# A change to a kernel

A Trainium2 kernel in Tile. Each change is traced through the code before it is run; then its result is given, and at the end why.

## The inputs

From the reference program:

~~~python
D_MODEL = 1024
BATCH = 1
SEQ = 1024
DEPTH = 2
GRID_W = 64
CTX_LEN = 256
Q_BLOCK = 128
ROPE_THETA = 10000.0
EPS = 1e-6
N_MOD = 6
MLA_HEADS = 8
MLA_NOPE = 64
MLA_ROPE = 32
MLA_V = 64
MLA_Q_RANK = 384
MLA_KV_RANK = 256
POOL_WINDOWS = (2, 4, 8, 16)
POOL_WIDTH = 512
POOL_GROUP = POOL_WIDTH // len(POOL_WINDOWS)
MIX0_IN = MLA_Q_RANK + MLA_KV_RANK + MLA_ROPE + POOL_WIDTH
MIX0_OUT = MLA_HEADS * MLA_V + POOL_WIDTH
GQA_HEADS = 8
GQA_KV_HEADS = 2
GQA_HEAD_DIM = 128
GQA_GROUP = GQA_HEADS // GQA_KV_HEADS
GQA_Q_W = GQA_HEADS * GQA_HEAD_DIM
GQA_KV_W = GQA_KV_HEADS * GQA_HEAD_DIM
D_FF = 2816
CONV_W = 3
N_EVEN = (DEPTH + 1) // 2
N_ODD = DEPTH // 2
kernel_name = 'hybrid_mla_pool_gqa_convffn_dit'
_drawn_inputs = setup_inputs
def setup_inputs(seed: int = 0) -> dict:
    key = jax.random.key(seed)
    ks = iter(jax.random.split(key, 32))
    D = D_MODEL
    def normal(shape, scale=1.0):
        return jax.random.normal(next(ks), shape, jnp.float32) * scale
    def gain(shape):
        return 1.0 + 0.05 * normal(shape)
    return {
        'x': normal((BATCH, SEQ, D)),
        'c': normal((BATCH, D)),
        'ctx': normal((BATCH, CTX_LEN, D)),
        'c_ctx': normal((D,)),
        'w_mod': normal((DEPTH, D, N_MOD * D), D ** -0.5),
        'b_mod': normal((DEPTH, N_MOD * D), 0.02),
        'mix0_w_in': normal((N_EVEN, D, MIX0_IN), D ** -0.5),
        'mla_g_q': gain((N_EVEN, MLA_Q_RANK)),
        'mla_w_uq': normal((N_EVEN, MLA_Q_RANK, MLA_HEADS * (MLA_NOPE + MLA_ROPE)), MLA_Q_RANK ** -0.5),
        'mla_g_kv': gain((N_EVEN, MLA_KV_RANK)),
        'mla_w_uk': normal((N_EVEN, MLA_KV_RANK, MLA_HEADS * MLA_NOPE), MLA_KV_RANK ** -0.5),
        'mla_w_uv': normal((N_EVEN, MLA_KV_RANK, MLA_HEADS * MLA_V), MLA_KV_RANK ** -0.5),
        'pool_w': normal((N_EVEN, len(POOL_WINDOWS), POOL_GROUP, POOL_GROUP), POOL_GROUP ** -0.5),
        'pool_scale': gain((N_EVEN, POOL_WIDTH)),
        'mix0_w_out': normal((N_EVEN, MIX0_OUT, D), MIX0_OUT ** -0.5),
        'gqa_w_in': normal((N_ODD, D, GQA_Q_W + 2 * GQA_KV_W), D ** -0.5),
        'gqa_g_q': gain((N_ODD, GQA_HEAD_DIM)),
        'gqa_g_k': gain((N_ODD, GQA_HEAD_DIM)),
        'gqa_w_out': normal((N_ODD, GQA_Q_W, D), GQA_Q_W ** -0.5),
        'ffn_w_up': normal((DEPTH, D, 2 * D_FF), D ** -0.5),
        'ffn_conv_w': normal((DEPTH, CONV_W, D_FF), CONV_W ** -0.5),
        'ffn_conv_b': normal((DEPTH, D_FF), 0.02),
        'ffn_w_down': normal((DEPTH, D_FF, D), D_FF ** -0.5),
        'g_final': gain((D,)),
    }
def setup_inputs(seed=0):
    import zlib
    import numpy as np
    out = dict(_drawn_inputs(seed))
    spreads = {}
    factors = {'ctx': 3.414,
     'mla_g_q': 8.0,
     'mla_g_kv': 5.288,
     'gqa_g_q': 8.0,
     'gqa_g_k': 8.0,
     'ffn_conv_b': 5.111}
    for name, (base, spread) in spreads.items():
        noise = np.random.default_rng([zlib.crc32(name.encode()), seed]).standard_normal(out[name].shape)
        drawn = base * np.exp(spread * noise) if base else spread * noise
        out[name] = __import__('jax').numpy.asarray(drawn.astype(out[name].dtype))
    for name, factor in factors.items():
        out[name] = (out[name] * factor).astype(out[name].dtype)
    return out
~~~

## The kernel

This version passes the check below. Parts that the changes do not touch are left out, as marked.

~~~python
import numpy as np
import concourse.bass as bass
import concourse.tile as tile
from concourse import mybir
F32 = mybir.dt.float32
F32R = mybir.dt.float32r
BF16 = mybir.dt.bfloat16
AF = mybir.ActivationFunctionType
ALU = mybir.AluOpType
AX = mybir.AxisListType
PSUM = bass.MemoryType.PSUM
D = 1024
# ... lines 13 to 20 left out
LAG = 2
LATE = 2
NV = 5
ENGINES = {mybir.EngineType.PE, mybir.EngineType.DVE, mybir.EngineType.Activation, mybir.EngineType.Pool}
CH = {0: (0, 512), 1: (512, 512), 2: (1024, 256)}
KV, Q = (4, 5), (6, 7, 8)
PADL, PADC, PADW = 8, 8 + 1024 + 8, 1024 + 256 + 24
GQ, GKV, PSC, G1Q, G1K, GFIN, NCOL = 0, 3, 5, 9, 10, 11, 19
def f32(ap):
    return ap.bitcast(F32)
def backbone(tc, a):
    nc = tc.nc
    V, S, P, PE, dma = nc.vector, nc.scalar, nc.gpsimd, nc.tensor, nc.sync
    live = []
    def pool(name, bufs, side, space=None):
        kw = {} if space is None else {"space": space}
        if space is None:
            kw["side"] = side
        cm = tc.tile_pool(name=name, bufs=bufs, reuse_waits="tile", **kw)
        p = cm.__enter__()
        live.append(cm)
        def close():
            live.remove(cm)
            cm.__exit__(None, None, None)
        return p, close
    def mm3(out, pairs, first=True, last=True):
        n = 3 * len(pairs)
        i = 0
        for (wh, wl), (xh, xl) in pairs:
            for w, x in ((wh, xh), (wh, xl), (wl, xh)):
                PE.matmul(out, w, x, start=first and i == 0, stop=last and i == n - 1)
                i += 1
    cpool, _ = pool("const", 1, "left")
    ident = cpool.tile([128, 128], F32, name="ident")
    cols = cpool.tile([128, NCOL], F32, name="cols")
    bmod = cpool.tile([128, 2, 48], F32, name="bmod")
    convw = cpool.tile([128, 2, 4, NF], F32, name="convw")
    ones = cpool.tile([128, 128], F32R, name="ones")
    sel = cpool.tile([128, 240], F32R, name="sel")
    epst = cpool.tile([128, 1], F32, name="epst")
    mods = [cpool.tile([128, 48, 2], F32, name=f"mod{l}") for l in (0, 1)]
    mod = {(l, w): mods[l][:, :, w] for l in (0, 1) for w in (0, 1)}
    V.memset(f32(ones), 1.0)
    V.memset(f32(sel), 0.0)
    V.memset(f32(sel[:, 112:128]), 1.0)
    V.memset(epst, EPS)
    wpool, _ = pool("w", 1, "left")
    def wload(src, n=1024, p=None, tag="w", bufs=2, halves=True):
        p = p or wpool
        raw = wpool.tile([128, 1024], F32, name="raw", tag="raw", bufs=2)
        dma.dma_start(raw[:, :n], src)
        def split(act=False, later=False):
            hi, lo = [p.tile([128, 1024], F32R, name=f"w{z}", tag=tag + z if halves else tag, bufs=bufs) for z in "hl"]
            def low(eng=V):
                eng.tensor_sub(lo[:, :n], raw[:, :n], f32(hi[:, :n]))
                return hi, lo
            if act:
                S.copy(hi[:, :n], raw[:, :n])
            else:
                P.tensor_scalar(out=hi[:, :n], in0=raw[:, :n], scalar1=1.0, scalar2=0.0, op0=ALU.mult, op1=ALU.add)
            return low if later else low()
        return split
    def wsplit(src, n=1024, **kw):
        return wload(src, n, **kw)()
    def wk(w, k, m0=0, m1=128):
# ... lines 86 to 96 stand in the diff
    def newton(v, ss, n, width, tmp, dst):
        S.activation(v, ss, AF.Identity, scale=1.0 / width, bias=epst[:, 0:1])
        ln = tmp("y", n)
        S.activation(ln, v, AF.Ln)
        S.activation(dst, ln, AF.Exp, scale=-0.5)
        def rest():
            V.tensor_mul(ln, dst, dst)
            V.scalar_tensor_tensor(out=v, in0=ln, scalar=-0.5, in1=v, op0=ALU.mult, op1=ALU.mult)
            V.scalar_tensor_tensor(out=dst, in0=v, scalar=1.5, in1=dst, op0=ALU.add, op1=ALU.mult)
        return rest
    def add_squares(xs, n, tmp, eng=None, acc=None):
        for j, x in enumerate(xs):
            if acc is None:
                acc = tmp("x", n)
                S.activation(acc, x, AF.Square)
            else:
                sq = tmp("y", n)
                S.activation(sq, x, AF.Square)
                (eng or (V if j >= len(xs) - 2 else P)).tensor_add(acc, acc, sq)
        return acc
    def squares(xs, n, tmp, eng=None, acc=None):
        acc = add_squares(xs, n, tmp, eng, acc)
        hi, lo = tmp.pair(n)
        S.copy(hi, acc)
        V.tensor_sub(lo, acc, f32(hi))
        return acc, hi, lo
    def total(sq, n, psb):
        _, hi, lo = sq
        bank = psb("ss")[:, :n]
        PE.matmul(bank, ones, hi, start=True, stop=False)
        PE.matmul(bank, ones, lo, start=False, stop=True)
        return bank
    def rms_of(sq, n, width, tmp, psb, dst):
        newton(sq[0], total(sq, n, psb), n, width, tmp, dst)()
    def rms(xs, n, width, tmp, psb, dst):
        rms_of(squares(xs, n, tmp), n, width, tmp, psb, dst)
    def norm(xs, n, tmp, psb):
        r = tmp("r", n)
        rms(xs, n, D, tmp, psb, r)
        return r
    def modulate(xs, r, n, m, first, tmp, dsts):
        for k, (x, dst) in enumerate(zip(xs, dsts)):
            for f in modulate1(k, x, r, n, m, first, tmp, dst):
                f()
    def modulate1(k, x, r, n, m, first, tmp, dst, pool=True):
        even = k % 2 == 0 or not pool
        hi, lo = dst
        sh = m[:, first * 8 + k : first * 8 + k + 1]
        sc = m[:, first * 8 + 8 + k : first * 8 + 9 + k]
        t = []
        def scale():
            t.append(tmp("y" if k % 2 == 0 else "z", n))
            if even:
                V.scalar_tensor_tensor(out=t[0], in0=x, scalar=sc, in1=r, op0=ALU.mult, op1=ALU.mult)
            else:
                P.tensor_mul(t[0], x, r)
                P.tensor_scalar(out=t[0], in0=t[0], scalar1=sc, scalar2=sh, op0=ALU.mult, op1=ALU.add)
        def high():
            if even:
                S.activation(hi, t[0], AF.Identity, bias=sh)
            else:
                S.copy(hi, t[0])
        def low():
            if even:
                V.scalar_tensor_tensor(out=lo, in0=t[0], scalar=sh, in1=f32(hi), op0=ALU.add, op1=ALU.subtract)
# ... lines 162 to 175 left out
    def load_silc(tile_of):
        sil = []
        for w in (0, 1):
            sil.append(tile_of(f"silc{w}"))
# ... lines 180 to 209 left out
        if (mt, c) not in raws:
# ... lines 211 to 236 left out
    def psb(name="b"):
        return ps.tile([128, 512], F32, name=name, tag="b", bufs=8)
    xp, close_xp = pool("xin", 1, "right")
    tmp = Tmp(xp, x=2, y=2, z=2, hi=2, lo=2, r=2, mrow=1)
    xin, H = {}, {}
    win = {}
    order = [4, 5, 6, 7, 8, 9, 3, 2, 1, 0]
    def getw(i, **kw):
        if i < len(order) and order[i] not in win:
            win[order[i]] = wload(a["win0"][order[i]], **kw)
    def split(mt):
        if mt in win and callable(win[mt]):
            win[mt] = win[mt](mt not in (4, 5, 6))
    prows = {}
    def evac(mt, c, b):
# ... lines 252 to 260 left out
        elif mt < 9:
# ... lines 262 to 264 left out
    def mm_part(mt, c):
        b = psb()[:, : CH[c][1]]
        mm3(b, [(wk(win[mt], k), H[c][k]) for k in range(8)])
# ... lines 268 to 270 left out
    def load_x(c):
        c0, n = CH[c]
        xin[c] = []
        for k in range(8):
            if k % 2 == 0:
# ... lines 276 to 278 left out
                elif c == 0 or k < 4:
                    t2 = row(k // 2 % 2, name="xin")
            if c == 1 and k > 3:
                xin[c].append(hp.tile([128, 512], F32, name="xin", tag="h", bufs=40))
                dma.dma_start(xin[c][k], a["xl"][k, :, c0 : c0 + n])
                continue
# ... lines 285 to 287 left out
            xin[c].append(t)
    def load_mod(n, half):
        res = []
        for k in range(8):
            res.append(hp.tile([128, 512], F32, name="wn", tag="h", bufs=40))
            dma.dma_start(res[-1], a["wmodn"][n, half, k])
        return res
    def mod_rows(ws):
        b = psb("mod")[:2]
# ... lines 297 to 301 left out
    def mod_turn(n, half, t, one):
        b = psb("turn")
# ... lines 304 to 339 left out
    getw(0)
    getw(1)
    g01, g11 = load_mod(0, 1), load_mod(1, 1)
    sq = squares(xin[0], 512, tmp, V)
    t0 = mod_rows(g00)
    r = tmp("r", 512)
    rms_of(sq, 512, D, tmp, psb, r)
# ... lines 347 to 351 left out
    split(4)
    split(5)
    getw(2, p=xp, tag="w", bufs=1)
# ... lines 355 to 358 left out
    def parts(mts, c, ks, banks):
        for k in ks:
            for mt in mts:
                if mt not in banks:
                    banks[mt] = psb()[:, : CH[c][1]]
                mm3(banks[mt], [(wk(win[mt], k), H[c][k])], first=k == 0, last=k == 7)
# ... lines 365 to 371 left out
    split(6)
# ... lines 373 to 375 left out
    ss2 = total(sq2, 256, psb)
    r2, r1 = tmp("r", 256), tmp("r", 512)
    rest2 = newton(sq2[0], ss2, 256, D, tmp, r2)
# ... lines 379 to 385 left out
    ss1 = total(sq1, 512, psb)
    scaled(2, r2)
    rest1 = newton(sq1[0], ss1, 512, D, tmp, r1)
# ... lines 389 to 399 left out
    tp, close_tp = pool("ta", 1, "right")
    tmp = Tmp(tp, x=3, y=2, hi=2, lo=2, r=1)
    edge = tp.tile([128, 4, 16], F32, name="edge")
    dma.dma_start(edge, a["edge"])
    rt = tp.tile([128, 2, NLAT], F32, name="rt")
# ... lines 405 to 408 left out
    jobs = [(0, n, k) for n in (2, 3) for k in range(8)]
    ph = tp.tile([128, 512], F32R, name="ph")
    pl = tp.tile([128, 512], F32R, name="pl")
    class LowRank:
        def __init__(self, mts, width, gcol, c):
            self.mts, self.width, self.gcol, self.c, self.n = mts, width, gcol, c, CH[c][1]
            self.xs = [raw_of(mt, c) for mt in mts]
            self.sq = squares(self.xs, self.n, tmp, V)
        def sum(self):
            self.ss = total(self.sq, self.n, psb)
        def root(self):
            self.r = tmp("r", self.n)
            self.rest = newton(self.sq[0], self.ss, self.n, self.width, tmp, self.r)
        def apply(self):
            self.rest()
# ... lines 424 to 429 left out
    def rope_eo(e, o, c, dst, rows, keep, eng=P):
        c0, n = CH[c]
        if c < 2:
            cs, sn = rt[:rows, 0, c0 : c0 + n], rt[:rows, 1, c0 : c0 + n]
            res = []
            for x, y, op in ((e, o, ALU.subtract), (o, e, ALU.add)):
# ... lines 436 to 439 left out
                res.append(r)
        else:
            res = [e, o]
        def rest():
            ps = [[t[:rows] for t in tmp.pair(n)] for _ in res]
            for r, (hi, _) in zip(res, ps):
                S.copy(hi, r)
            for i, (r, (hi, lo)) in enumerate(zip(res, ps)):
                V.tensor_sub(lo, r, f32(hi))
                dma.dma_start(dst(i, 0), f32(hi[:keep]))
                dma.dma_start(dst(i, 1), f32(lo[:keep]))
        return rest
    class PoolOut:
# ... lines 453 to 460 left out
        def product(self, c):
            self.b[c] = psb()[:, : CH[c][1]]
            mm3(self.b[c], [(wk((ph, pl), self.g), self.x[c])])
# ... lines 464 to 472 left out
    def qk(j, bank):
        res = []
        for x, (src, k0, nk) in enumerate(((Q, 0, 3), (KV, 3, 2))):
            for c in (2, 0, 1):
# ... lines 477 to 490 left out
                res.append(piece)
        return res
    def window(mt):
        prow = prows[mt]
        wd = WINDOWS[mt]
        cur, step = prow, 1
        while step < wd:
            h0 = 1 if step == 1 else step // 2
            nxt = row(1, name="psum")
            if step == 1:
                P.tensor_add(nxt[:, 1:PADW], prow[:, 0 : PADW - 1], prow[:, 1:PADW])
                lo_, hi_ = 1, PADW
            else:
                P.tensor_add(nxt[:, lo_ + h0 : hi_ - h0], cur[:, lo_ : hi_ - 2 * h0], cur[:, lo_ + 2 * h0 : hi_])
                lo_, hi_ = lo_ + h0, hi_ - h0
            cur, step = nxt, step * 2
        def rest():
            for s0, n in ((PADL, NLAT), (PADC, NCTX)):
                V.tensor_mul(cur[:, s0 : s0 + 8], cur[:, s0 : s0 + 8], edge[:, mt, 0:8])
                V.tensor_mul(cur[:, s0 + n - 8 : s0 + n], cur[:, s0 + n - 8 : s0 + n], edge[:, mt, 8:16])
                V.scalar_tensor_tensor(
                    out=prow[:, s0 : s0 + n], in0=cur[:, s0 : s0 + n], scalar=1.0 / wd, in1=prow[:, s0 : s0 + n],
                    op0=ALU.mult, op1=ALU.subtract,
                )
        return rest
    def mod_stream(n):
        b = [psb("mod")[:2] for _ in (0, 1)]
        def step(k):
            w = wpool.tile([128, 1024], F32, name="wn", tag="raw", bufs=2)
            dma.dma_start(w, a["wmodg"][n, k])
            for h in (0, 1):
                PE.matmul(b[h], scol[:, k, :], w[:, h * 512 : h * 512 + 512], start=k == 0, stop=k == 7)
        def end():
            for h in (0, 1):
                t = tmp("y", 512)[:2]
                S.copy(t, b[h])
                mod_turn(2 + n, h, t, 0.0)
        return [lambda k=k: step(k) for k in range(8)] + [end]
    jobs = [(0, 3, k) for k in range(8)]
    loaded = []
    def bg():
        if loaded:
            loaded.pop(0)()
        if jobs:
            j = jobs.pop(0)
            wm = mod_load(*j, tp)
            loaded.append(lambda: mod_cols(*j, (0, 1), wm))
    in_order = tc.manual_schedule(engines=ENGINES)
    in_order.__enter__()
    getw(3)
    split(7)
    getw(4)
# ... lines 543 to 548 left out
    split(8)
    k1 = LowRank(KV, 256, GKV, 1)
    b = mm_part(7, 2)
    getw(5)
# ... lines 553 to 561 left out
    praw = wpool.tile([128, 1024], F32, name="raw", tag="raw", bufs=2)
    dma.dma_start(praw[:, :512], a["pw"])
    part(8, 0)
    split(9)
# ... lines 566 to 570 left out
    getw(6)
# ... lines 572 to 583 left out
    split(3)
    q2.apply()
    q1.root()
    getw(7)
# ... lines 588 to 593 left out
    def steps(n=1):
        for _ in range(n):
            stream.pop(0)()
    fs = {}
    def eo(c):
        c0, n = CH[c]
        xs = [low[mt, c] for mt in Q]
        e, o = psb()[:, :n], psb()[:, :n]
# ... lines 602 to 607 left out
    split(2)
# ... lines 609 to 627 left out
    getw(8)
# ... lines 629 to 633 left out
    split(1)
# ... lines 635 to 640 left out
    getw(9)
# ... lines 642 to 645 left out
    po[3].product(0)
    po[3].parts(1)
    po[3].product(2)
# ... lines 649 to 652 left out
    split(0)
    po[3].product(1)
# ... lines 655 to 667 left out
    po[2].product(0)
    po[2].parts(1)
    po[2].product(2)
# ... lines 671 to 675 left out
    po[2].product(1)
    evac(0, 2, b)
    wv = wload(a["wuv"])
# ... lines 679 to 693 left out
    fill = qk(0, psb)
    fill.pop(0)()
    fill.pop(0)()
    wv = wv(True)
    po[1].product(0)
    po[1].parts(1)
    po[1].product(2)
    po[1].out(0)
    fill.pop(0)()
    po[1].product(1)
# ... lines 704 to 706 left out
    fill.pop(0)()
# ... lines 708 to 710 left out
    fill.pop(0)()
    po[0].product(0)
    po[0].parts(1)
    po[0].product(2)
    po[0].out(0)
    fill.pop(0)()
    po[0].product(1)
# ... lines 718 to 725 left out
    class Attn:
# ... lines 727 to 731 left out
        def slot(self, scores=None):
# ... lines 733 to 737 left out
            if self.exps and self.exps[0][0] < self.now:
                _, n, f = self.exps.pop(0)
                f()
                if n < 512 and self.exps and self.exps[0][0] < self.now and self.exps[0][1] < 512:
                    self.exps.pop(0)[2]()
            for f in todo:
                f()
            first = self.units.pop(0)[1]() if self.units and self.units[0][0]() else None
            if len(self.late) >= LATE or (first is None and self.late):
                self.late.pop(0)()
            if first:
                self.late.append(first)
            if self.fill:
                self.fill.pop(0)()
        def flush(self):
            while self.exps or self.early or self.units or self.late:
                self.slot()
        def stage(self, qat, kh, kl, q0, lat, sc, *weigh):
# ... lines 756 to 761 left out
            for pieces in plan:
                def scores(pieces=pieces):
                    t = self.bank()
                    todo = []
                    for n, (i, kc) in enumerate(pieces):
# ... lines 767 to 772 left out
                        todo.append(lambda r=rows[i], o=o, kc=kc: r.piece(o, kc))
# ... lines 774 to 776 left out
        class Row:
# ... lines 778 to 783 left out
            def piece(self, s, kc):
                mx, n, at = self.mx, self.n, self.at
                j = len(self.parts)
                self.parts.append((s, kc))
# ... lines 788 to 792 left out
                if isinstance(self.neg, float):
# ... lines 794 to 797 left out
                for j, (s, kc) in enumerate(parts):
                    at.exps.append((at.now, s.shape[-1], lambda s=s, kc=kc, j=j: self.exp(s, kc, j)))
            def exp(self, s, kc, j):
                if self.p is None:
# ... lines 802 to 804 left out
                if j == self.n - 1:
                    self.at.early.append(self.normalise)
# ... lines 807 to 813 left out
        def weigh(self, rows, kts, pv, done):
# ... lines 815 to 818 left out
            for u in range(0, n, 2):
                def first(u=u):
# ... lines 821 to 828 left out
                    def second():
                        if u == 0:
                            out.append(self.ps.tile([128, 256], F32, name="pv", tag="pv", bufs=1))
# ... lines 832 to 840 left out
                self.units.append((ready, first))
    def vpart(t, bank):
        t0 = t % 4 * 128
        b = bank()
        mm3(b, [(tuple(x[:, t0 : t0 + 128] for x in low[KV[k], t // 4]), tuple(x[:, k * 512 : k * 512 + 512] for x in wv)) for k in range(2)])
# ... lines 846 to 851 left out
    for t in range(NV):
        vpart(t, psb)
# ... lines 854 to 857 left out
    def prob():
        ring.append(ring.pop(0))
        return ring[-1][:, :T]
    at = Attn(ap, psS, lambda name: ap.tile([128, 512], F32R, name=name, tag=name, bufs=LATE + 1), prob)
# ... lines 862 to 865 left out
    for h in range(8):
# ... lines 867 to 872 left out
        elif j < 3:
# ... lines 874 to 876 left out
        def done(q0, last, i=i, j=j):
            def f(out):
                d0, s0 = i * 64, 64 - i * 64
                t = ap.tile([128, 256], F32, name="vo", tag="vo", bufs=1)
                S.copy(t, out)
                o = al[d0 : d0 + 64, q0 : q0 + 256]
                P.tensor_scalar(out=o, in0=t[s0 : s0 + 64, :], scalar1=1.0, scalar2=0.0, op0=ALU.mult, op1=ALU.add)
                P.tensor_add(o, o, t[d0 : d0 + 64, :])
                if last and i == 1 and j < 3:
                    dma.dma_start(d_al[j], al[:, :T])
# ... lines 887 to 915 left out
    def psb(name="b"):
        return ps.tile([128, 512], F32, name=name, tag="b", bufs=8)
    def project(ws, groups, ops, l, first, ks):
        jobs = [(g, mt) for g in range(len(groups)) for mt in range(8)]
        got = {0: first}
        def get(i):
            if i < len(jobs) and i not in got:
                got[i] = wsplit(ws[jobs[i][1]])
        for i, (g, mt) in enumerate(jobs):
            for q, c in enumerate(groups[g]):
                n = CH[c][1]
                b = psb()[:, :n]
# ... lines 928 to 935 left out
    for c in (0, 2, 1):
        c0, n = CH[c]
        A[c] = alloc_h(hp, c, HB)
        for k in range(8):
# ... lines 940 to 944 left out
            elif k < 4:
# ... lines 946 to 952 left out
    tmp = Tmp(np_, x=3, y=2, z=1, hi=1, lo=1)
    H = {}
    KS = (0, 2, 1, 4, 3, 6, 5, 7)
    class Norm:
# ... lines 957 to 959 left out
        def add(self, eng=None, tile_of=None):
# ... lines 961 to 964 left out
            else:
                sq = (tile_of or tmp)("y", self.n)
                S.activation(sq, x, AF.Square)
                (eng or (V if self.i > 5 else P)).tensor_add(self.acc, self.acc, sq)
            self.i += 1
        def split(self):
            self.sq = (self.acc,) + tmp.pair(self.n)
            S.copy(self.sq[1], self.acc)
            V.tensor_sub(self.sq[2], self.acc, f32(self.sq[1]))
        def total(self):
            self.ss = total(self.sq, self.n, psb)
        def root(self):
            self.r = tmp("r", self.n)
            self.rest = newton(self.acc, self.ss, self.n, D, tmp, self.r)
# ... lines 979 to 982 left out
        def mods(self, between=(), pool=True):
# ... lines 984 to 991 left out
            for f in plan:
                if f:
                    f()
                elif between:
                    between.pop(0)()
            for f in between:
                f()
    def normed(l, c, first):
        H[c] = alloc_h(hp, c, HB)
        n = CH[c][1]
        modulate(xs_of(c), norm(xs_of(c), n, tmp, psb), n, mod[l, 1 if c == 2 else 0], first, tmp, H[c])
    for g, mt in project(a["wout0"], ((0, 2), (1,)), A, 0, w0out, (4, 5, 6, 7, 0, 1, 2, 3)):
# ... lines 1004 to 1008 left out
    def ffn(l, chunks, mods, finish):
# ... lines 1010 to 1024 left out
        for f in range(NF):
# ... lines 1026 to 1031 left out
            def gate(c):
                n = CH[c][1]
                b = psb("g")[:, :n]
                mm3(b, [(wk(W[f, 0], k), H[c][k]) for k in range(8)])
                S.copy(g[:, G0[c] : G0[c] + n], b)
            def upper(c):
                n = CH[c][1]
                us[c] = psb("u")[:, :n]
# ... lines 1040 to 1058 left out
            def product(c, d, c0=None, n=None, b=None):
                if n is None:
                    c0, n = CH[c]
                b = psb("d")[:, :n] if b is None else b
                mm3(b, [(wk(W[e, 2], d), tuple(x[:, c0 : c0 + n] for x in acts[e])) for e in (f - 1, f)])
                def update():
                    x = xc[:, d, :] if c == 2 else xl[d][:, c0 : c0 + n]
                    m = mod[l, 1 if c == 2 else 0]
                    V.scalar_tensor_tensor(out=x, in0=b, scalar=m[:, 40 + d : 41 + d], in1=x, op0=ALU.mult, op1=ALU.add)
                return update
            if f == NF - 1:
                finish(gate, upper, conv, mix, lambda: down(f), product, lambda _, n: fp.tile([128, 1284], F32, name="sq", tag="g", bufs=2)[:, :n])
                break
            if 2 in chunks:
                gate(0); up(f + 1, 0); gate(2); upper(0); upper(2); mix(2)
                down(f)
                gate(1); up(f + 1, 1); upper(1); mix(0); mix(1)
            else:
                gate(0); up(f + 1, 0); gate(1); upper(0); mix(0)
                down(f)
                up(f + 1, 1); upper(1); mix(1)
            for _ in range(4):
                if mods:
                    mod_cols(*mods.pop(0))
            if f % 2 == 1:
                for c in chunks:
                    for d in range(8):
                        product(c, d)()
        close_dp()
        close_fp()
    norms = {}
    wx = {}
    regions = []
    def finish0(gate, upper, conv, mix, down, product, spare):
        regions.append(tc.manual_schedule(engines=ENGINES))
        regions[-1].__enter__()
        down()
        wx["q0"] = wload(a["win1"][0], p=keep, tag="wx", halves=False)
        gate(0)
        gate(1)
        conv(0)
        upper(0)
        wx["q0"] = wx["q0"]()
        wx["v0"] = wload(a["wv1"][0])
        mix(0)
        upper(1)
        wx["v1"] = wload(a["wv1"][1])
        conv(1)
        mix(1)
        for c in (0, 2, 1):
            norms[c] = Norm(1, c, 0)
        n0, n2, n1 = norms[0], norms[2], norms[1]
        for d in range(8):
            product(0, d)()
            n0.add()
        gate(2)
        upper(2)
        n0.split()
        conv(2)
        wx["v0"] = wx["v0"](True, True)(P)
        ups = [product(1, d) for d in range(3)]
        n0.total()
        mix(2)
        tables("natural_log_exp_and_others", False)
        n0.root()
        ups += [product(1, d) for d in range(3, 8)]
        for f in ups[:4]:
            f()
        wx["v1"] = wx["v1"](True, True)(P)
        n0.rest()
        for d in range(0, 8, 2):
            b = psb("d")
            fs = [product(2, d + i, b=b[:, i * 256 : i * 256 + 256]) for i in (0, 1)]
            ups.append(lambda fs=fs: [f() for f in fs])
        n0.mods(ups[4:])
    mods1 = [(0, 5, k, (0, 1)) for k in range(8)] + [(1, n, k, (0, 1) if n < 2 else (0,)) for n in range(6) for k in range(8)]
    ffn(0, (0, 1, 2), mods1, finish0)
    vp, close_vp = pool("v1", 1, "left")
# ... lines 1137 to 1142 stand in the diff
    dma.dma_start(rs, a["rs"])
    k1 = [[row(g, F32R, f"k1{g}{h}") for h in "hl"] for g in (0, 1)]
    qtiles = {}
    def q_of(h, c):
        c0, n = CH[c]
        if h in (2, 3):
            if h not in qtiles:
                qtiles[h] = keep.tile([128, NLAT], F32, name="q", tag="wx", bufs=2)
            return qtiles[h][:, c0 : c0 + n]
        if h < 2:
            if 0 not in qtiles:
                qtiles[0] = keep.tile([128, 2048], F32, name="q", tag="xc")
            return qtiles[0][:, c0 + h * 1024 :][:, :n]
        if (h, c) not in qtiles:
            qtiles[h, c] = hp.tile([128, 512], F32, name="q", tag="h", bufs=HB)
        return qtiles[h, c]
    def rope1(b, c, gcol, dst, n):
        c0 = CH[c][0]
        t = tmp("y", n)
        V.scalar_tensor_tensor(out=t, in0=b, scalar=cols[:, gcol : gcol + 1], in1=rc[:, c0 : c0 + n], op0=ALU.mult, op1=ALU.mult)
        for d0 in (0, 64):
            s0 = 64 - d0
            V.scalar_tensor_tensor(
                out=dst[d0 : d0 + 64], in0=b[s0 : s0 + 64], scalar=cols[s0 : s0 + 64, gcol : gcol + 1],
                in1=rs[s0 : s0 + 64, c0 : c0 + n], op0=ALU.mult, op1=ALU.mult,
            )
        P.tensor_add(dst, dst, t)
    win = {0: wx["q0"]}
    def getw(i):
        win[i] = wload(a["wv1"][int(i[1])] if isinstance(i, str) else a["win1"][i])
    def split(i):
        win[i] = win[i](True, True)(P)
    def product(mt, c, ks=range(8), b=None):
        if b is None:
            b = psb("qk")[:, : CH[c][1]]
        mm3(b, [(wk(win[mt], k), H[c][k]) for k in ks], first=ks[0] == 0, last=ks[-1] == 7)
        return b
    class Key:
# ... lines 1181 to 1200 stand in the diff
            V.tensor_sub(lo, t, f32(hi))
# ... lines 1202 to 1221 stand in the diff
        for k in ks:
            for t in ts:
                if t not in banks:
                    banks[t] = bank()[:, :256]
                t0 = t * 128 - CH[c][0]
                mm3(banks[t], [(tuple(x[:, t0 : t0 + 128] for x in H[c][k]), tuple(x[:, (k % 4) * 256 : (k % 4) * 256 + 256] for x in wv[k // 4]))], first=k == 0, last=k == 7)
    def keep_values(ts, banks):
        for t in ts:
            hi, lo = v1[t]
            S.copy(hi, banks[t])
            V.tensor_sub(lo, banks[t], f32(hi))
    def roots(g, c):
        r, v = f32(half("r")), f32(half("v"))
        newton(v, ssq.pop((g, c)), 512, 128, tmp, r)()
        return r
    def scales(g, c, r, bank):
        b = bank()
        for i in range(4):
            PE.transpose(b[:, i * 128 : i * 128 + 128], r[:, i * 128 : i * 128 + 128], ident)
        x, y = (t[:, 4 * c : 4 * c + 4, 4 * g : 4 * g + 4] for t in (rq, nrq))
        S.activation(x, b.rearrange("p (i h z) -> p i h z", i=4, z=16)[:, :, 4 * g : 4 * g + 4, 0], AF.Copy, scale=128 ** -0.5)
        P.tensor_scalar(out=y, in0=x, scalar1=-1.0, scalar2=1.0, op0=ALU.mult, op1=ALU.mult)
    def half(name):
        return hp.tile([128, 512], F32R, name=name, tag="h", bufs=HB)
    n0, n2, n1 = norms[0], norms[2], norms[1]
    bv = {}
    pending = []
    values(range(4), KS, bv)
    getw(8)
    getw(9)
    for _ in range(8):
        n1.add(V)
    n1.split()
    b = product(0, 0, range(6))
    n1.total()
    product(0, 0, range(6, 8), b)
    pending.append((0, 0, b))
    split(8)
    n1.root()
    split(9)
    keep_values(range(4), bv)
    n1.rest()
    pending.append((8, 0, product(8, 0)))
# ... lines 1265 to 1330 stand in the diff
    for c in (0, 1):
        hi, lo = q0s[c]
        S.copy(hi, q_of(0, c))
# ... lines 1334 to 1340 stand in the diff
    keep_values((4, 5), bv)
    close_ps()
    close_tp()
    close_n()
    ap, close_ap = pool("att1", 1, "right")
    psS, close_psS = pool("psS1", 1, None, PSUM)
    at = Attn(ap, psS, half, lambda: ap.tile([128, T], F32, name="p", tag="p", bufs=5))
    A = {c: [None] * 8 for c in (0, 1)}
    qs = {}
    def qsplit(h):
        qs[h] = [wpool.tile([128, NLAT], F32R, name=f"q{z}", tag=f"w{z}", bufs=2) for z in "hl"]
        def piece(c):
            hi, lo = (x[:, 512 * c : 512 * c + 512] for x in qs[h])
            P.tensor_scalar(out=hi, in0=q_of(h, c), scalar1=1.0, scalar2=0.0, op0=ALU.mult, op1=ALU.add)
            V.tensor_sub(lo, q_of(h, c), f32(hi))
        return [lambda: piece(0), lambda: piece(1)]
    def vfill(t):
        b = {}
        values((t,), range(8), b, lambda: at.bank("T"))
        keep_values((t,), b)
    at.fill += [lambda t=t: vfill(t) for t in (6, 7)]
    at.fill += [lambda c=c: scales(1, c, rB[c], lambda: at.bank("T")) for c in (0, 1)]
    for h in range(8):
        g = h // 4
        for q0 in (0, 256, 512, 768):
            if q0 == 512:
                if h < 7:
                    at.fill += qsplit(h + 1)
                else:
                    w1out = wsplit(a["wout1"][0])
            def done(out, h=h, c=q0 // 512, o=q0 % 512):
                if A[c][h] is None:
                    A[c][h] = (half("oh"), half("ol"))
                hi, lo = (x[:, o : o + 256] for x in A[c][h])
                t = f32(half("vo")[:, :256])
                S.copy(t, out)
                P.tensor_scalar(out=hi, in0=t, scalar1=1.0, scalar2=0.0, op0=ALU.mult, op1=ALU.add)
                P.tensor_sub(lo, t, f32(hi))
            def pv(t, g=g):
                return tuple(x[:, g * 128 : g * 128 + 128] for x in v1[t])
            def qat(q, h=h):
                if h == 0:
                    return tuple(x[:, q % 512 : q % 512 + 128] for x in q0s[q // 512])
                return tuple(x[:, q : q + 128] for x in qs[h])
            def sc(i, h=h, t=q0 // 128):
                return rq[:, t + i, h : h + 1], nrq[:, t + i, h : h + 1]
            at.stage(qat, *k1[g], q0, True, sc, range(10), pv, done)
    at.flush()
    regions[-1].__exit__(None, None, None)
    close_psS()
    close_ap()
    close_vp()
    close_keep()
    ps, close_ps = pool("pse", 1, None, PSUM)
    def psb(name="b"):
        return ps.tile([128, 512], F32, name=name, tag="b", bufs=8)
    np_, close_n = pool("n2", 1, "right")
    tmp = Tmp(np_, x=2, y=2, z=2, hi=1, lo=1, r=1)
    for g, mt in project(a["wout1"], ((0,), (1,)), A, 1, w1out, range(8)):
        if mt == 7:
            normed(1, g, 3)
    def finish1(gate, upper, conv, mix, down, product, spare):
        regions.append(tc.manual_schedule(engines=ENGINES))
        regions[-1].__enter__()
        down()
# ... lines 1406 to 1416 left out
        for c0, n in pieces:
            acc = tmp("x", n)
            for d in range(8):
                product(None, d, c0, n)()
# ... lines 1421 to 1423 left out
                else:
                    sq = tmp("y", n)
                    S.activation(sq, x, AF.Square)
                    (V if d > 5 else P).tensor_add(acc, acc, sq)
# ... lines 1428 to 1433 left out
            def late(c0=c0, n=n, sq=(acc, hi, lo)):
                r = tmp("r", n)
                newton(sq[0], total(sq, n, psb), n, D, tmp, r)()
# ... lines 1437 to 1443 left out
    while live:
        live.pop().__exit__(None, None, None)
# ... lines 1446 to 1524 left out
~~~

## The check

Each version is built for the chip and then run in the instruction-level simulator with its race detector on. The run must end, and the outputs must be finite and agree with the reference within bounds. A version can fail by a data race, a semaphore race, a deadlock, NaN or inf, wrong values, a read of memory that it has not written, or a refusal by the build. The simulator fills memory that was never written with NaN and refuses most reads of bytes that still belong to an earlier tile. Tile gives a tile its slot at its first write; tiles of one tag take their slots in the order in which the code first writes them, while other ready work may be reordered; a deadlock over slots is found when the kernel is built. The race detector takes semaphore waits and drains, with what follows from them, as order. Queue order serves between TensorE's matmuls and transposes, except in the row-tile case below; on another engine it does not order a compute instruction's write after an earlier compute instruction's read, whatever the distance. It also counts as data races, when nothing orders them, two engines on one PSUM bank and 32-partition quadrant, reads included; two matmuls from different row tiles of one tiling mode into one bank and quadrant; and two Pool instructions in which different Q7 cores both read or both write the same 16 partitions, the cores being counted from each operand's start partition. A wait on an engine's compute instruction covers its earlier compute instructions. Most reads of SBUF or PSUM bytes last written under another tensor's name are refused, padding included.

## Change 1, to the kernel above

~~~diff
--- before.py
+++ after.py
@@ -86,11 +86,18 @@
         return tuple(x[:, k * 128 + m0 : k * 128 + m1] for x in w)
     class Tmp:
         def __init__(self, p, **bufs):
-            self.p, self.bufs = p, bufs
+            self.p, self.bufs, self.turn = p, bufs, {}
+        def also(self, p, *tags):
+            self.turn = {t: (p, self.p) for t in tags}
         def __call__(self, tag, n, dt=F32):
             if tag == "r" and "r" not in self.bufs:
                 tag = "x"
-            t = self.p.tile([128, 512], dt, name=tag, tag=tag, bufs=self.bufs[tag])
+            p, bufs = self.p, self.bufs[tag]
+            if tag in self.turn:
+                p, q = self.turn[tag]
+                self.turn[tag] = q, p
+                bufs = bufs if p is self.p else 1
+            t = p.tile([128, 512], dt, name=tag, tag=tag, bufs=bufs)
             return t[:, :n]
         def pair(self, n):
             return self("hi", n, F32R), self("lo", n, F32R)
@@ -1137,6 +1144,7 @@
     v1 = [[vp.tile([128, 256], F32R, name=f"v1{t}{h}") for h in "hl"] for t in range(10)]
     rq, nrq = (vp.tile([128, 8, 8], F32, name=n) for n in ("rq", "nrq"))
     tp, close_tp = pool("tb", 1, "right")
+    tmp.also(tp, "z")
     rc = tp.tile([128, NLAT], F32, name="rc")
     rs = tp.tile([128, NLAT], F32, name="rs")
     dma.dma_start(rc, a["rc"])
@@ -1181,20 +1189,20 @@
         def __init__(self, g, c, b):
             self.g, self.c, self.b, self.n = g, c, b, CH[c][1]
             self.sq = squares([b], self.n, tmp)
-        def total(self):
-            self.ss = total(self.sq, self.n, psb)
-            self.r = tmp("r", self.n)
-            self.rest = newton(self.sq[0], self.ss, self.n, 128, tmp, self.r)
+        def middle(self):
+            n = self.n
+            ss, self.r = total(self.sq, n, psb), tmp("r", n)
+            self.rest = newton(self.sq[0], ss, n, 128, tmp, self.r)
+            self.t = tmp("z", n)
+            if self.c < 2:
+                rope1(self.b, self.c, G1K, self.t, n)
         def end(self):
             c0, n = CH[self.c]
-            self.total()
-            t = tmp("z", n)
+            t = self.t
+            self.rest()
             if self.c < 2:
-                rope1(self.b, self.c, G1K, t, n)
-                self.rest()
                 V.tensor_mul(t, t, self.r)
             else:
-                self.rest()
                 V.scalar_tensor_tensor(out=t, in0=self.b, scalar=cols[:, G1K : G1K + 1], in1=self.r, op0=ALU.mult, op1=ALU.mult)
             hi, lo = (x[:, c0 : c0 + n] for x in k1[self.g])
             S.copy(hi, t)
@@ -1202,20 +1210,25 @@
     ssq = {}
     class Query:
         def __init__(self, h, c, b):
-            self.h, self.c = h, c
+            self.h, self.c, self.b = h, c, b
             sq, (hi, lo) = tmp("y", 512), tmp.pair(512)
             S.activation(sq, b, AF.Square)
             P.tensor_scalar(out=hi, in0=sq, scalar1=1.0, scalar2=0.0, op0=ALU.mult, op1=ALU.add)
             V.tensor_sub(lo, sq, f32(hi))
             self.sq = hi, lo
-            rope1(b, c, G1Q, q_of(h, c), 512)
-        def end(self):
+        def middle(self):
             h, i = self.h, (self.h // 4, self.c)
             if i not in ssq:
                 ssq[i] = psb("ssq")
             st = sel[:, 112 - 16 * h : 240 - 16 * h]
             for z, x in enumerate(self.sq):
                 PE.matmul(ssq[i], st, x, start=h % 4 == 0 and z == 0, stop=h % 4 == 3 and z == 1)
+            rope1(self.b, self.c, G1Q, q_of(h, self.c), 512)
+        def end(self):
+            if (self.h, self.c) == (3, 1):
+                for c in (0, 1):
+                    r = roots(0, c)
+                    later.append(lambda c=c, r=r: scales(0, c, r, psb))
     wv = wx["v0"], wx["v1"]
     def values(ts, ks, banks, bank=lambda: psb("v")):
         c = ts[0] // 4
@@ -1265,66 +1278,65 @@
     n1.mods([lambda: n2.add(V)] * 8)
     n2.split()
     pending.append((9, 0, product(9, 0)))
+    pending.append((0, 1, product(0, 1, KS)))
+    started, later = None, []
+    def step():
+        nonlocal started
+        last, started = started, None
+        if last:
+            last.middle()
+        if pending:
+            mt, c, b = pending.pop(0)
+            started = Key(mt - 8, c, b) if mt > 7 else Query(mt, c, b)
+        if last:
+            last.end()
+    def job(mt, c):
+        b = product(mt, c, range(4))
+        if len(pending) > 1:
+            step()
+        product(mt, c, range(4, 8), b)
+        pending.append((mt, c, b))
+        while later:
+            later.pop(0)()
+        step()
     n2.total()
     n2.root()
+    pending.append((8, 1, product(8, 1)))
     n2.rest()
     n2.mods(pool=False)
     win[1] = wload(a["win1"][1], p=keep, tag="wx", halves=False)
-    seq = [8, 9, "v0", "v1", 2, 3, 4, 5, 6, 7, "v0", "v1"]
-    jobs = [(0, 1), (8, 1), (9, 1), (8, 2), (9, 2), (1, 0), (1, 1), "v"] + [(h, c) for h in range(2, 8) for c in (0, 1)]
-    started = waiting = None
-    def advance():
-        nonlocal started
-        if started:
-            started.end()
-            if isinstance(started, Query) and (started.h, started.c) == (3, 1):
-                for c in (0, 1):
-                    r = roots(0, c)
-                    later.append(lambda c=c, r=r: scales(0, c, r, psb))
-            started = None
-        if pending:
-            mt, c, b = pending.pop(0)
-            started = Key(mt - 8, c, b) if mt > 7 else Query(mt, c, b)
-    later = []
-    for job in jobs:
-        if job == "v":
-            bv = {}
-            wv = win["v0"], win["v1"]
-            values((8, 9), range(8), bv)
-            advance()
-            keep_values((8, 9), bv)
-            split(2)
-            split(3)
-            getw(4)
-            getw(5)
-            continue
-        mt, c = job
-        pending.append((mt, c, product(mt, c)))
-        for f in later:
-            f()
-        later = []
-        advance()
-        if len(pending) > 1 and mt < 8:
-            advance()
-        if job == (9, 1):
-            split(1)
-            getw("v0")
-        elif job == (9, 2):
-            split("v0")
-            getw("v1")
-        elif job == (1, 0):
-            split("v1")
-            getw(2)
-            getw(3)
-        elif mt > 2 and c == 0:
-            nxt = {3: 4, 4: 5, 5: 6, 6: 7, 7: "v0"}[mt]
-            split(nxt)
-            if mt < 6:
-                getw({3: 6, 4: 7, 5: "v0"}[mt])
-            elif mt == 6:
-                getw("v1")
+    job(9, 1)
+    split(1)
+    getw("v0")
+    job(8, 2)
+    job(9, 2)
+    split("v0")
+    getw("v1")
+    job(1, 0)
+    split("v1")
+    getw(2)
+    getw(3)
+    job(1, 1)
+    bv = {}
+    wv = win["v0"], win["v1"]
+    values((8, 9), range(8), bv)
+    step()
+    keep_values((8, 9), bv)
+    split(2)
+    split(3)
+    getw(4)
+    getw(5)
+    after = {3: (4, 6), 4: (5, 7), 5: (6, "v0"), 6: (7, "v1"), 7: ("v0", None)}
+    for h in range(2, 8):
+        job(h, 0)
+        if h in after:
+            i, j = after[h]
+            split(i)
+            if j:
+                getw(j)
+        job(h, 1)
     while pending:
-        advance()
+        step()
     last = started
     wv = [win["v0"]] * 2
     q0s = {c: (half("qh"), half("ql")) for c in (0, 1)}
@@ -1334,7 +1346,7 @@
         V.tensor_sub(lo, q_of(0, c), f32(hi))
     split("v1")
     values((4, 5), range(4), bv)
-    last.end()
+    last.middle()
     wv = [win["v0"], win["v1"]]
     values((4, 5), range(4, 8), bv)
     rB = {c: roots(1, c) for c in (0, 1)}
~~~

### Trace

1. Hunks in order.
 - `Tmp`: a `turn` map and `also`; a tag in `turn` alternates between two pools, one slot in the foreign pool.
 - After `tp` "tb" opens: `tmp.also(tp, "z")`, one more [128, 512] F32 slot.
 - `Key`: `total` becomes `middle`, which also takes `z` and runs `rope1`; `end` keeps the rest. Tags x, y, z, hi, lo; one `ss` bank.
 - `Query`: `rope1` leaves the constructor for `middle`, after the `ssq` matmuls; `end` calls `roots` for (3, 1).
 - Driver: products (0,1) and (8,1) are issued earlier; `step`/`job` replace `advance` and the loop; the weight calls are written out.
 - Tail: `last.end()` becomes `last.middle()`.

2. `Tmp`. With `turn["z"] = (tp, np_)` the first call takes `tp`, stores `(np_, tp)`, and uses `bufs = 1` since `p is self.p` is false. The second takes `np_` with `bufs["z"]` = 1. The third returns to `tp`. Other tags miss `turn` and behave as before; "r" still becomes "x", since this `Tmp(np_, x=3, y=2, z=1, hi=1, lo=1)` has no r. `close_tp()` runs after `roots`, and after it `tmp` is not called until it is rebound with pool "n2". Growth is 2 KiB per partition in "tb". The total there cannot be formed, because other pools' lines are left out.

3. Scoping. `nonlocal started` finds `started, later = None, []` in `backbone`. `last` is local to `step`. `Query.end` reads `later` at call time. In `Key.middle`, `total(...)` resolves to the outer function, as a class body is no enclosing scope for methods. The new `i`, `j` in `backbone` are not read by the printed closures that run later. Names hold.

4. Early products. `product(0, 1, KS)` has `ks[0] == 0` and `ks[-1] == 7`, so start and stop are right. `H[1]` is written by `n1.mods`, issued before. `win[0]` is `wx["q0"]` and `win[8]` was split earlier. `product(8, 1)` sits between `n2.root()` and `n2.rest()` and touches neither. In `job`, `range(4)` starts and `range(4, 8)` stops; an `ss` or `ssq` group opened between lies in another tile, hence another bank, so `first_mm` clears nothing of this group (the Trainium skill, PSUM page: the cleared region is the output's own bank).

5. Do the eight banks suffice, PE being in order? Held banks:
 - Before `job(9, 1)`: (0,0),(8,0),(9,0),(0,1),(8,1) = 5; `v` banks freed by `keep_values`, both norm `ss` by their newton.
 - `job(9,1)`: 6 with its own. First `step` builds Query(0,0). Second runs its `middle`: `ssq[0,0]` makes 7, then `rope1` frees (0,0): 6. Key(8,0) starts.
 - `job(8,2)`: 7. `Key(8,0).middle` takes `ss`: 8, exactly full. S reads `ss` into `v`, freeing it, and `rope1` frees (8,0): 6. Then `Key(9,0).middle`: 7, down to 5.
 - `job(9,2)`: 6; `ssq[0,1]` makes 7, (0,1) freed: 6; Key(8,1) `ss` 7, then 5.
 - `job(1,0)`: 6, `ss` 7, then 5; Key(8,2) `ss` 6, and its bank is freed in `end`: 4.
 - `job(1,1)`: one pending, so a single step; 5, `ss` 6, then 4. `values((8, 9))`: 6.
 - Heads 2..7: at most the two `ssq`, the current and previous product, and one bank of `scales`, with the second pair of `ssq` starting after `roots` popped the first.
 The peak is 8 of 8. The `ss` that fills it is released by an S instruction needing nothing later on PE. No cycle.

6. Tag y, two slots. `Key.middle` holds `ln` until `end`, and `rope1`'s `t` is finished by `P.tensor_add(dst, dst, t)`. A following Query constructor writes `sq` before `Key.end`. Can that wait on `ln`? That would be a cycle, since `rest` follows `V.tensor_sub(lo, sq, f32(hi))` on V. Slots come from the free pool, and `t` has its last reader issued already, so `sq` takes `t`'s slot. For c = 2 there is no `t`, leaving one slot free anyway. `end` then frees `ln` before the next `middle` calls `rope1`. Two slots cover it.

7. Tag x, three slots. Key after Key: `acc1`, `r1`, then `acc2` from the new constructor: three. `last.end()` frees `acc1` and `r1` before `middle` takes `r2`. The norm's `acc` and `r` for n2 were last used in `n2.rest` and `n2.mods`, earlier. Full but not over.

8. Tags hi and lo, one slot each. `step` calls `last.middle()`, whose matmuls read the pair, before the next constructor writes it. The last pair, Query(7,1), is read by `last.middle()`, and no new pair is taken meanwhile: the q0 splits use `half`. n2's pair is read by `n2.total()` before Query(0,0). Closed by the order inside `step`.

9. Tag z. `t` is written in `middle` (or in `end` for c = 2) and last read by `V.tensor_sub(lo, t, f32(hi))` in `end`. The next `middle` comes after, so even one slot would serve. In `n1.mods` the turn makes each z wait for the one two back, looser than before.

10. Order of jobs against weights. Splits: 1 after (9,1), v0 after (9,2), v1 after (1,0), 2 and 3 after `values((8, 9))`, then `after` = 3:(4,6), 4:(5,7), 5:(6,"v0"), 6:(7,"v1"), 7:("v0",None), identical to the removed tables. `split(4)` reuses `win[2]`'s halves after product(2,1); `split("v0")` those of `win[8]` after (8,2). `split(1)` needs both "wx" slots of `win[0]`, whose last read, product(0,1), is now earlier. `raw` has two slots, each freed by a split preceding the next load but one.

11. `ssq` completeness. Query(3,1) is started in `job(3,1)`. In `job(4,0)` its `middle` adds the closing matmuls with stop, Query(4,0) is built, then `end` pops (0,0) and (0,1): heads 0..3 all added. `job(4,1)` drains `later` once. For group 1, `last.middle()` adds head 7 before `roots(1, c)`. Its `end` would do nothing for (7,1), so dropping it loses nothing.

12. `rope1` moved: `self.b` must live longer, and step 5 counted that. Its operands are unchanged: one PSUM input, SBUF tables, Pool touching only SBUF. `q_of(2, 0)` waits for `win[1]`, last read by product(1,1), earlier. `q_of(7, 1)` is now written after the q0 tiles; H[0]'s tiles are done by product(7,0), so "h" slots exist. `qsplit(7)` reads it far later, with Tile's semaphores ordering V and P.

13. Weighing. No certain fault was met. The tightest access is `ss` in `job(8,2)`, the eighth of eight banks, closed by the S read of `ss`; next is `sq` in y, closed by free-pool reuse of `t`. The remaining doubt is the unseen SBUF total for 2 KiB more. The forecast is that the version passes.

Verdict before the run: it passes the check (chance of passing: 82 in 100).

### Result

The version passed the check.

## Why change 1 passed

A near version deadlocked:

~~~text
DeadlockException: Deadlock detected!
Tile raw_15650 (needed by I-15651, InstDMACopy from kernel.py::71) is waiting for a slot of tag 'raw' (without tag= or offset=, a tile's tag is its name) of pool 'w' (bufs=2); all of that tag's slots are held by raw_15488, raw_15579.
Tile ss_15549 (needed by I-15550, InstMatmult from kernel.py::133) is waiting for a slot of tag 'b' of pool 'psd' (bufs=8); all of that tag's slots are held by qk_15215, qk_15319, qk_15344, qk_15420, qk_15447, qk_15490, qk_15524, ssq_15515.
If the tiles on a line above must be live at the same time, raise bufs= for their tag or give some of them another tag.
  line 1531, in kernel: nc = build(arrays)
[cut]
~~~

From that version to this one (the hunks that bear on the fault; 2 others are left out):

~~~diff
--- before.py
+++ after.py
@@ -1190,18 +1190,18 @@
             self.g, self.c, self.b, self.n = g, c, b, CH[c][1]
             self.sq = squares([b], self.n, tmp)
-        def total(self):
-            self.ss = total(self.sq, self.n, psb)
-            self.r = tmp("r", self.n)
-            self.rest = newton(self.sq[0], self.ss, self.n, 128, tmp, self.r)
+        def middle(self):
+            n = self.n
+            ss, self.r = total(self.sq, n, psb), tmp("r", n)
+            self.rest = newton(self.sq[0], ss, n, 128, tmp, self.r)
+            self.t = tmp("z", n)
+            if self.c < 2:
+                rope1(self.b, self.c, G1K, self.t, n)
         def end(self):
             c0, n = CH[self.c]
-            self.total()
-            t = tmp("z", n)
+            t = self.t
+            self.rest()
             if self.c < 2:
-                rope1(self.b, self.c, G1K, t, n)
-                self.rest()
                 V.tensor_mul(t, t, self.r)
             else:
-                self.rest()
                 V.scalar_tensor_tensor(out=t, in0=self.b, scalar=cols[:, G1K : G1K + 1], in1=self.r, op0=ALU.mult, op1=ALU.mult)
             hi, lo = (x[:, c0 : c0 + n] for x in k1[self.g])
@@ -1217,6 +1217,5 @@
             V.tensor_sub(lo, sq, f32(hi))
             self.sq = hi, lo
-            rope1(b, c, G1Q, q_of(h, c), 512)
-        def end(self):
+        def middle(self):
             h, i = self.h, (self.h // 4, self.c)
             if i not in ssq:
@@ -1225,4 +1224,10 @@
             for z, x in enumerate(self.sq):
                 PE.matmul(ssq[i], st, x, start=h % 4 == 0 and z == 0, stop=h % 4 == 3 and z == 1)
+            rope1(self.b, self.c, G1Q, q_of(h, self.c), 512)
+        def end(self):
+            if (self.h, self.c) == (3, 1):
+                for c in (0, 1):
+                    r = roots(0, c)
+                    later.append(lambda c=c, r=r: scales(0, c, r, psb))
     wv = wx["v0"], wx["v1"]
     def values(ts, ks, banks, bank=lambda: psb("v")):
@@ -1275,65 +1280,62 @@
     pending.append((9, 0, product(9, 0)))
     pending.append((0, 1, product(0, 1, KS)))
-    n2.total()
-    n2.root()
-    n2.rest()
-    n2.mods(pool=False)
-    pending.append((8, 1, product(8, 1)))
-    win[1] = wload(a["win1"][1], p=keep, tag="wx", halves=False)
-    seq = [8, 9, "v0", "v1", 2, 3, 4, 5, 6, 7, "v0", "v1"]
-    jobs = [(9, 1), (8, 2), (9, 2), (1, 0), (1, 1), "v"] + [(h, c) for h in range(2, 8) for c in (0, 1)]
-    started = waiting = None
-    def advance():
+    started, later = None, []
+    def step():
         nonlocal started
-        if started:
-            started.end()
-            if isinstance(started, Query) and (started.h, started.c) == (3, 1):
-                for c in (0, 1):
-                    r = roots(0, c)
-                    later.append(lambda c=c, r=r: scales(0, c, r, psb))
-            started = None
+        last, started = started, None
+        if last:
+            last.middle()
         if pending:
             mt, c, b = pending.pop(0)
             started = Key(mt - 8, c, b) if mt > 7 else Query(mt, c, b)
-    later = []
-    for job in jobs:
-        if job == "v":
-            bv = {}
-            wv = win["v0"], win["v1"]
-            values((8, 9), range(8), bv)
-            advance()
-            keep_values((8, 9), bv)
-            split(2)
-            split(3)
-            getw(4)
-            getw(5)
-            continue
-        mt, c = job
-        pending.append((mt, c, product(mt, c)))
-        for f in later:
-            f()
-        later = []
-        advance()
-        if len(pending) > 1 and mt < 8:
-            advance()
-        if job == (9, 1):
-            split(1)
-            getw("v0")
-        elif job == (9, 2):
-            split("v0")
-            getw("v1")
-        elif job == (1, 0):
-            split("v1")
-            getw(2)
-            getw(3)
-        elif mt > 2 and c == 0:
-            nxt = {3: 4, 4: 5, 5: 6, 6: 7, 7: "v0"}[mt]
-            split(nxt)
-            if mt < 6:
-                getw({3: 6, 4: 7, 5: "v0"}[mt])
-            elif mt == 6:
-                getw("v1")
+        if last:
+            last.end()
+    def job(mt, c):
+        b = product(mt, c, range(4))
+        if len(pending) > 1:
+            step()
+        product(mt, c, range(4, 8), b)
+        pending.append((mt, c, b))
+        while later:
+            later.pop(0)()
+        step()
+    n2.total()
+    n2.root()
+    pending.append((8, 1, product(8, 1)))
+    n2.rest()
+    n2.mods(pool=False)
+    win[1] = wload(a["win1"][1], p=keep, tag="wx", halves=False)
+    job(9, 1)
+    split(1)
+    getw("v0")
+    job(8, 2)
+    job(9, 2)
+    split("v0")
+    getw("v1")
+    job(1, 0)
+    split("v1")
+    getw(2)
+    getw(3)
+    job(1, 1)
+    bv = {}
+    wv = win["v0"], win["v1"]
+    values((8, 9), range(8), bv)
+    step()
+    keep_values((8, 9), bv)
+    split(2)
+    split(3)
+    getw(4)
+    getw(5)
+    after = {3: (4, 6), 4: (5, 7), 5: (6, "v0"), 6: (7, "v1"), 7: ("v0", None)}
+    for h in range(2, 8):
+        job(h, 0)
+        if h in after:
+            i, j = after[h]
+            split(i)
+            if j:
+                getw(j)
+        job(h, 1)
     while pending:
-        advance()
+        step()
     last = started
     wv = [win["v0"]] * 2
~~~

PSUM tag `b` has `bufs=8`, and the queue of unfinished products is where this could break. Before `job(9, 1)` five banks are pending. In `job`, `if len(pending) > 1: step()` and a second `step()` retire up to two entries per product. By `job(8, 2)` there are seven: six products and `ssq`. `Key(8,0).middle` takes `ss` as the eighth; S reads it into `v` and `rope1` releases the key's bank. The count then falls.

The near version gave these key products one `advance()` each, because its second stood under `len(pending) > 1 and mt < 8`. Query (0,0) freed its bank in the constructor at (9,1). At (8,2) its `end` opened `ssq`, and Key (8,0) started. At (9,2) the held banks are (8,0), (9,0), (0,1), (8,1), (9,1), (8,2), (9,2) and `ssq`: eight. `Key.end` then asked for `ss`. The message says exactly this: seven `qk`, `ssq_15515`, and `ss_15549` waiting. Key (8,0)'s bank could be released only after that `ss`. The `raw_15650` line is likely downstream.

The rule is the code's eight slots with slot release after the last reader; the message confirms it. The build stopped, so the near version gives no program.

On a chip. No chip run of this version is shown, and a pass in the simulator leaves that open.

The trace in hindsight. Step 5 decided it: its recount to a peak of eight at `job(8, 2)`, with `ss` released by S, agrees with the code, and it is the same resource on which the near version stuck. Recounted, the totals 5, 6, 7, 8, then 6, 7, 5 hold, as do three x slots and two y slots. Step 12's "so "h" slots exist" rested on lines left out, since the full count of that tag cannot be formed; step 2 left the SBUF total open. The pass settles both for the build.

To carry over. When a software-pipelined loop is reordered, count the PSUM slots held at each trip, including the accumulator that retiring an entry itself needs, and check that entries retire fast enough to leave that slot.
